# Folding the RMS scale and modulation into the router, gather and DFT operands, with rescheduled modulation fills and PE warm-up matmuls around both MoE layers

A Trainium2 kernel in Tile, reviewed for correctness before it was run.

## The reference

~~~python
import jax
import jax.numpy as jnp
from jax import lax
import numpy as np
D_MODEL = 1024
BATCH = 1
SEQ = 256
DEPTH = 2
GRID_W = 64
CTX_LEN = 256
HEAD_DIM = 64
NA_HEADS = 8
NA_WIDTH = NA_HEADS * HEAD_DIM
NA_WIN_ROWS = 8
NA_WIN_COLS = 16
NA_QBLOCK_COLS = 16
NA_KBLOCK_COLS = 2 * NA_WIN_COLS
LRU_WIDTH = D_MODEL // 2
LRU_BLOCKS = 8
LRU_BLOCK = LRU_WIDTH // LRU_BLOCKS
LRU_CONV_W = 4
LRU_C = 8.0
MIX_WIDTH = NA_WIDTH + LRU_WIDTH
MIX_IN_WIDTH = 3 * NA_WIDTH + 2 * LRU_WIDTH
FNET_GROUPS = 4
N_EXPERTS = 16
N_EXPERT_GROUPS = 4
EXPERTS_PER_GROUP = N_EXPERTS // N_EXPERT_GROUPS
TOP_K = 2
D_FF_EXPERT = 512
N_EVEN_LAYERS = (DEPTH + 1) // 2
N_ODD_LAYERS = DEPTH // 2
RMS_EPS = 1e-6
MASK_VALUE = -1e30
kernel_name = "hybrid_na_rglru_fnet_grouped_moe"
def rmsnorm(x, gain):
    xf = x.astype(jnp.float32)
    y = xf * lax.rsqrt(jnp.mean(xf * xf, axis=-1, keepdims=True) + RMS_EPS)
    return (y * gain.astype(jnp.float32)).astype(x.dtype)
def modulate(h, shift, scale):
    return h * (1 + scale) + shift
def na_tables(rows):
    kr = min(NA_WIN_ROWS, rows)
    r = np.arange(rows)
    row_start = np.clip(r - kr // 2, 0, rows - kr)
    key_rows = row_start[:, None] + np.arange(kr)
    ncb = GRID_W // NA_QBLOCK_COLS
    c0 = np.arange(ncb) * NA_QBLOCK_COLS
    kb = np.clip(c0 - NA_WIN_COLS // 2, 0, GRID_W - NA_KBLOCK_COLS)
    key_cols = kb[:, None] + np.arange(NA_KBLOCK_COLS)
    q_cols = c0[:, None] + np.arange(NA_QBLOCK_COLS)
    col_start = np.clip(q_cols - NA_WIN_COLS // 2, 0, GRID_W - NA_WIN_COLS)
    idx = (key_rows[:, None, :, None] * GRID_W + key_cols[None, :, None, :]).reshape(rows, ncb, kr * NA_KBLOCK_COLS)
    kc = key_cols[:, None, :]
    valid = (kc >= col_start[..., None]) & (kc < col_start[..., None] + NA_WIN_COLS)
    dr = key_rows - r[:, None] + (NA_WIN_ROWS - 1)
    dc = np.clip(kc - q_cols[..., None], 1 - NA_WIN_COLS, NA_WIN_COLS - 1) + (NA_WIN_COLS - 1)
    return idx.astype(np.int32), valid, dr, dc, kr
def neighbourhood_attention(q, k, v, k_ctx, v_ctx, rpb):
    B, N, H, dh = q.shape
    rows = N // GRID_W
    ncb = GRID_W // NA_QBLOCK_COLS
    idx, valid, dr, dc, kr = na_tables(rows)
    n_keys = kr * NA_KBLOCK_COLS
    bias = rpb.astype(jnp.float32)[:, dr[:, None, None, :, None], dc[None, :, :, None, :]]
    bias = jnp.where(valid[None, None, :, :, None, :], bias, MASK_VALUE)
    bias = bias.transpose(1, 0, 2, 3, 4, 5).reshape(rows, H, ncb, NA_QBLOCK_COLS, n_keys)
    q_rows = q.reshape(B, rows, ncb, NA_QBLOCK_COLS, H, dh).transpose(1, 0, 2, 3, 4, 5)
    def row_block(args):
        q_r, idx_r, bias_r = args
        k_g = jnp.take(k, idx_r, axis=1)
        v_g = jnp.take(v, idx_r, axis=1)
        s_win = jnp.einsum("bcqhd,bckhd->bhcqk", q_r, k_g, preferred_element_type=jnp.float32) + bias_r[None]
        s_ctx = jnp.einsum("bcqhd,bjhd->bhcqj", q_r, k_ctx, preferred_element_type=jnp.float32)
        p = jax.nn.softmax(jnp.concatenate([s_win, s_ctx], axis=-1), axis=-1).astype(v.dtype)
        return (jnp.einsum("bhcqk,bckhd->bcqhd", p[..., :n_keys], v_g)
                + jnp.einsum("bhcqj,bjhd->bcqhd", p[..., n_keys:], v_ctx))
    o = lax.map(row_block, (q_rows, jnp.asarray(idx), bias))
    return o.transpose(1, 0, 2, 3, 4, 5).reshape(B, N, H * dh)
def centred_depthwise_conv(x, w, b):
    T = x.shape[1]
    lo = LRU_CONV_W // 2
    xp = jnp.pad(x, ((0, 0), (lo, LRU_CONV_W - 1 - lo), (0, 0)))
    y = b
    for tap in range(LRU_CONV_W):
        y = y + w[tap] * xp[:, tap:tap + T]
    return y
def rglru_coeffs(xc, w_r, b_r, w_i, b_i, lam):
    B, T, W = xc.shape
    xb = xc.reshape(B, T, LRU_BLOCKS, LRU_BLOCK)
    r = jax.nn.sigmoid(jnp.einsum("bthi,hij->bthj", xb, w_r.astype(jnp.float32)).reshape(B, T, W) + b_r.astype(jnp.float32))
    i = jax.nn.sigmoid(jnp.einsum("bthi,hij->bthj", xb, w_i.astype(jnp.float32)).reshape(B, T, W) + b_i.astype(jnp.float32))
    log_a = -LRU_C * r * jax.nn.softplus(-lam.astype(jnp.float32))
    return jnp.exp(log_a), jnp.sqrt(-jnp.expm1(2.0 * log_a)) * (i * xc)
def linear_scan(a, b):
    def combine(left, right):
        return left[0] * right[0], right[0] * left[1] + right[1]
    return lax.associative_scan(combine, (a, b), axis=1)
def bidirectional_rglru(x_lat, x_ctx, w_r, b_r, w_i, b_i, lam):
    x_lat = x_lat.astype(jnp.float32)
    x_ctx = x_ctx.astype(jnp.float32)
    outs = []
    for d in range(2):
        a_c, b_c = rglru_coeffs(x_ctx, w_r[d], b_r[d], w_i[d], b_i[d], lam[d])
        a_l, b_l = rglru_coeffs(x_lat, w_r[d], b_r[d], w_i[d], b_i[d], lam[d])
        if d == 1:
            a_c, b_c, a_l, b_l = (jnp.flip(t, axis=1) for t in (a_c, b_c, a_l, b_l))
        h0 = linear_scan(a_c, b_c)[1][:, -1]
        a_prefix, h_l = linear_scan(a_l, b_l)
        h = h_l + a_prefix * h0[:, None, :]
        if d == 1:
            h = jnp.flip(h, axis=1)
        outs.append(h)
    return outs[0] + outs[1]
def grouped_moe(h, router_w, router_bias, w_gate, w_up, w_down):
    B, T, D = h.shape
    scores = jax.nn.sigmoid(jnp.einsum("btd,de->bte", h, router_w, preferred_element_type=jnp.float32))
    sel = scores + router_bias.astype(jnp.float32)
    grp = sel.reshape(B, T, N_EXPERT_GROUPS, EXPERTS_PER_GROUP)
    grp_score = lax.top_k(grp, TOP_K)[0].sum(-1)
    best = jnp.argmax(grp_score, axis=-1)
    in_group = (jnp.arange(N_EXPERTS) // EXPERTS_PER_GROUP)[None, None, :] == best[..., None]
    _, idx = lax.top_k(jnp.where(in_group, sel, -jnp.inf), TOP_K)
    w = jnp.take_along_axis(scores, idx, axis=-1)
    w = w / jnp.sum(w, axis=-1, keepdims=True)
    gates = jnp.sum(jax.nn.one_hot(idx, N_EXPERTS, dtype=jnp.float32) * w[..., None], axis=-2).astype(h.dtype)
    out = jnp.zeros_like(h)
    for e in range(N_EXPERTS):
        y = (jax.nn.silu(h @ w_gate[e]) * (h @ w_up[e])) @ w_down[e]
        out = out + gates[..., e:e + 1] * y
    return out
def setup_inputs(seed: int = 0) -> dict:
    key = jax.random.key(seed)
    keys = iter(jax.random.split(key, 32))
    D = D_MODEL
    def nrm(shape, scale):
        return jax.random.normal(next(keys), shape, jnp.float32) * scale
    x = nrm((BATCH, SEQ, D), 1.0)
    c = nrm((BATCH, D), 1.0)
    ctx = nrm((BATCH, CTX_LEN, D), 1.0)
    c_ctx = nrm((D,), 1.0)
    ada_w = nrm((DEPTH, D, 6 * D), 0.5 * D ** -0.5)
    ada_b = nrm((DEPTH, 6 * D), 0.02)
    norm_mix = 1.0 + nrm((DEPTH, D), 0.02)
    norm_ffn = 1.0 + nrm((DEPTH, D), 0.02)
    mix_w_in = nrm((N_EVEN_LAYERS, D, MIX_IN_WIDTH), D ** -0.5)
    mix_w_out = nrm((N_EVEN_LAYERS, MIX_WIDTH, D), MIX_WIDTH ** -0.5)
    na_q_norm = 1.0 + nrm((N_EVEN_LAYERS, HEAD_DIM), 0.02)
    na_k_norm = 1.0 + nrm((N_EVEN_LAYERS, HEAD_DIM), 0.02)
    na_rpb = nrm((N_EVEN_LAYERS, NA_HEADS, 2 * NA_WIN_ROWS - 1, 2 * NA_WIN_COLS - 1), 0.5)
    lru_conv_w = nrm((N_EVEN_LAYERS, LRU_CONV_W, LRU_WIDTH), LRU_CONV_W ** -0.5)
    lru_conv_b = nrm((N_EVEN_LAYERS, LRU_WIDTH), 0.02)
    lru_gate_r_w = nrm((N_EVEN_LAYERS, 2, LRU_BLOCKS, LRU_BLOCK, LRU_BLOCK), LRU_BLOCK ** -0.5)
    lru_gate_r_b = nrm((N_EVEN_LAYERS, 2, LRU_WIDTH), 0.02)
    lru_gate_i_w = nrm((N_EVEN_LAYERS, 2, LRU_BLOCKS, LRU_BLOCK, LRU_BLOCK), LRU_BLOCK ** -0.5)
    lru_gate_i_b = nrm((N_EVEN_LAYERS, 2, LRU_WIDTH), 0.02)
    a_pow_c = jax.random.uniform(next(keys), (N_EVEN_LAYERS, 2, LRU_WIDTH), jnp.float32, 0.9, 0.999)
    a0 = a_pow_c ** (1.0 / LRU_C)
    lru_lambda = jnp.log(a0) - jnp.log1p(-a0)
    fnet_w_out = nrm((N_ODD_LAYERS, D, D), D ** -0.5)
    router_w = nrm((D, N_EXPERTS), D ** -0.5)
    router_bias = nrm((N_EXPERTS,), 0.01)
    moe_w_gate = nrm((DEPTH, N_EXPERTS, D, D_FF_EXPERT), D ** -0.5)
    moe_w_up = nrm((DEPTH, N_EXPERTS, D, D_FF_EXPERT), D ** -0.5)
    moe_w_down = nrm((DEPTH, N_EXPERTS, D_FF_EXPERT, D), D_FF_EXPERT ** -0.5)
    return {"x": x, "c": c, "ctx": ctx, "c_ctx": c_ctx, "ada_w": ada_w, "ada_b": ada_b,
            "norm_mix": norm_mix, "norm_ffn": norm_ffn, "mix_w_in": mix_w_in, "mix_w_out": mix_w_out,
            "na_q_norm": na_q_norm, "na_k_norm": na_k_norm, "na_rpb": na_rpb,
            "lru_conv_w": lru_conv_w, "lru_conv_b": lru_conv_b,
            "lru_gate_r_w": lru_gate_r_w, "lru_gate_r_b": lru_gate_r_b,
            "lru_gate_i_w": lru_gate_i_w, "lru_gate_i_b": lru_gate_i_b, "lru_lambda": lru_lambda,
            "fnet_w_out": fnet_w_out, "router_w": router_w, "router_bias": router_bias,
            "moe_w_gate": moe_w_gate, "moe_w_up": moe_w_up, "moe_w_down": moe_w_down}
def reference(x, c, ctx, c_ctx, ada_w, ada_b, norm_mix, norm_ffn, mix_w_in, mix_w_out,
              na_q_norm, na_k_norm, na_rpb, lru_conv_w, lru_conv_b,
              lru_gate_r_w, lru_gate_r_b, lru_gate_i_w, lru_gate_i_b, lru_lambda,
              fnet_w_out, router_w, router_bias, moe_w_gate, moe_w_up, moe_w_down):
    B, N, D = x.shape
    silu_c = jax.nn.silu(c)
    silu_c_ctx = jax.nn.silu(c_ctx)
    def heads(t):
        return t.reshape(t.shape[0], t.shape[1], NA_HEADS, HEAD_DIM)
    for layer in range(DEPTH):
        li = layer // 2
        mod = silu_c @ ada_w[layer] + ada_b[layer]
        shift1, scale1, gate1, shift2, scale2, gate2 = jnp.split(mod[:, None, :], 6, axis=-1)
        h = modulate(rmsnorm(x, norm_mix[layer]), shift1, scale1)
        if layer % 2 == 0:
            mod_ctx = silu_c_ctx @ ada_w[layer, :, :2 * D] + ada_b[layer, :2 * D]
            h_ctx = modulate(rmsnorm(ctx, norm_mix[layer]), mod_ctx[:D], mod_ctx[D:])
            w_in = mix_w_in[li]
            q, k, v, xb, gb = jnp.split(h @ w_in, [NA_WIDTH, 2 * NA_WIDTH, 3 * NA_WIDTH, 3 * NA_WIDTH + LRU_WIDTH], axis=-1)
            k_c, v_c, xb_c = jnp.split(h_ctx @ w_in[:, NA_WIDTH:3 * NA_WIDTH + LRU_WIDTH], [NA_WIDTH, 2 * NA_WIDTH], axis=-1)
            q = rmsnorm(heads(q), na_q_norm[li]) * HEAD_DIM ** -0.5
            k = rmsnorm(heads(k), na_k_norm[li])
            k_c = rmsnorm(heads(k_c), na_k_norm[li])
            attn = neighbourhood_attention(q, k, heads(v), k_c, heads(v_c), na_rpb[li])
            xc_lat = centred_depthwise_conv(xb, lru_conv_w[li], lru_conv_b[li])
            xc_ctx = centred_depthwise_conv(xb_c, lru_conv_w[li], lru_conv_b[li])
            y = bidirectional_rglru(xc_lat, xc_ctx, lru_gate_r_w[li], lru_gate_r_b[li],
                                    lru_gate_i_w[li], lru_gate_i_b[li], lru_lambda[li])
            lru = jax.nn.gelu(gb) * y.astype(gb.dtype)
            mix = jnp.concatenate([attn, lru], axis=-1) @ mix_w_out[li]
        else:
            hg = h.astype(jnp.float32).reshape(B, N, FNET_GROUPS, D // FNET_GROUPS)
            f = jnp.fft.fft2(hg, axes=(1, 3), norm="ortho").real.reshape(B, N, D).astype(x.dtype)
            mix = f @ fnet_w_out[li]
        x = x + gate1 * mix
        h2 = modulate(rmsnorm(x, norm_ffn[layer]), shift2, scale2)
        x = x + gate2 * grouped_moe(h2, router_w, router_bias, moe_w_gate[layer], moe_w_up[layer], moe_w_down[layer])
    return x
_drawn_inputs = setup_inputs
def setup_inputs(seed=0):
    import zlib
    import numpy as np
    out = dict(_drawn_inputs(seed))
    spreads = {}
    factors = {'na_q_norm': 8.0,
     'na_k_norm': 8.0,
     'na_rpb': 3.162,
     'lru_gate_r_b': 24.829,
     'lru_gate_i_b': 4.668}
    for name, (base, spread) in spreads.items():
        noise = np.random.default_rng([zlib.crc32(name.encode()), seed]).standard_normal(out[name].shape)
        drawn = base * np.exp(spread * noise) if base else spread * noise
        out[name] = jnp.asarray(drawn.astype(out[name].dtype))
    for name, factor in factors.items():
        out[name] = (out[name] * factor).astype(out[name].dtype)
    return out
~~~

## The kernel before

This version passed the check below.

Parts that the change does not touch are left out, as marked.

~~~python
from collections import deque
from contextlib import ExitStack, nullcontext
import concourse.bass as bass
import concourse.tile as tile
from concourse import mybir
from concourse._compat import with_exitstack
F32 = mybir.dt.float32
F32R = mybir.dt.float32r
BF16 = mybir.dt.bfloat16
I32 = mybir.dt.int32
AF = mybir.ActivationFunctionType
ALU = mybir.AluOpType
AX = mybir.AxisListType
D = 1024
T = 256
NH = 8
NE = 16
CAP = 64
EPS = 1e-6
NEG = 1e30
NSLOT = 16
PRI = 50
LOW = 60
ADA = [(0, 4), (0, 5), (0, 6), (0, 7), (0, 8), (0, 9), (1, 0), (1, 2), (1, 1), (1, 3), (1, 6)]
FILL0 = [[(0, 10), (0, 11)], [(1, 4), (1, 5)], []]
FILL1 = [[(1, 10), (1, 11)], [], []]
GAP = [(1, j) for j in (7, 8, 9)]
ORDER = 'aaaQaBaaGaaVaapoa'
EK = 'ggggvggg'
EQ = 'vgvgvgvg'
EG = 'vgvgvgvg'
EV = 'ggvggvgg'
EO = 'ggvggvggvggvggvg'
EF = 'vvggggvggvvggvgg'
W_K = ('11111111', '00022220')
W_Q = ('00010000', '11311111')
W_G = ('00010000', '12221100', '00001111')
W_V = ('01001010', '00001321', '22220000')
HALVES = (0, 512, 1024)
CUTS = (0, 256, 512, 768, 1024)
class Chunk:
    def __init__(self, stream, name, src, by_cols=False):
        self.stream = stream
        self.name = name
        self.by_cols = by_cols
        self.src = [src[i] for i in range(2)]
        self.n = src.shape[2]
# ... lines 48 to 51 left out
    def __getitem__(self, index):
# ... lines 53 to 57 left out
        i, k = divmod(k, self.n)
        return self.part(i)[(slice(None), k, *cols)]
    def done(self, i):
        self.stream.give(self.keep(i))
# ... lines 62 to 66 left out
class Stream:
# ... lines 68 to 77 left out
    def add(self, items):
        for it in items:
            self.items.extend([(it, 0), (it, 1)] if isinstance(it, Chunk) else [it])
    def tile(self, s, name, dt=F32):
        return self.pool.tile([128, 2048], dt, tag=f"slot{s}", name=name)
    def alloc(self, chunk, i):
        s = self.free.popleft()
        self.where[chunk.name, i] = s, self.tile(s, f"slot{s}").rearrange("p (k f) -> p k f", k=chunk.n)
    def pump(self):
        while self.items:
            c, i, *cols = self.items[0]
            if not isinstance(c, Chunk):
                self.nc.sync.dma_start(out=c, in_=i)
            elif c.ready(i) or self.free:
                if not c.ready(i):
                    self.alloc(c, i)
                sl = (slice(None), slice(None), *cols)
                self.nc.sync.dma_start(out=c.part(i)[sl], in_=c.src[i][sl])
            else:
                break
            self.items.popleft()
# ... lines 99 to 127 left out
):
    nc = tc.nc
    ve, ac, te, gp = nc.vector, nc.scalar, nc.tensor, nc.gpsimd
    ENG = {"v": ve, "g": gp}
    const = ctx.enter_context(tc.tile_pool(name="const", bufs=1))
    slots = ctx.enter_context(tc.tile_pool(name="slots", bufs=1))
    data = ctx.enter_context(tc.tile_pool(name="data", bufs=1))
    tiny = ctx.enter_context(tc.tile_pool(name="tiny", bufs=1))
    ps = ctx.enter_context(tc.tile_pool(name="ps", bufs=4, space=bass.MemoryType.PSUM))
    def acc(name="acc"):
        return ps.tile([128, 512], F32, tag="acc", name=name)
    def wps(name="w"):
        return ps.tile([128, 512], F32, tag="w", name=name, bufs=3)
    def gps(name="g"):
        return ps.tile([128, 512], F32, tag="g", name=name, bufs=1)
    def buf(name, tag, size, bufs):
        return data.tile([128, size], F32, tag=tag, name=name, bufs=bufs)
    def t8k(name):
        return buf(name, "t8k", 2048, 2)
    def t4k(name):
        return buf(name, "t4k", 1024, 4)
    def t2k(name):
        return buf(name, "t2k", 520, 4)
    def t1k(name):
        return buf(name, "t1k", 256, 2)
    def a8(name, shape):
        return data.tile(shape, F32, tag="a8", name=name)
    def b8(name, shape):
        return data.tile(shape, F32, tag="b8", name=name)
    def tn(shape, name, dt=F32, bufs=1):
        return tiny.tile(shape, dt, tag=name, name=name, bufs=bufs)
# ... lines 159 to 176 left out
    WQ, WK, WV, WXB, WGB = range(5)
    s_h = [st.take() for _ in range(4)]
    smA = data.tile([94, 128], F32, tag="t1k", name="smA", bufs=2)
    smB = data.tile([96, 128], F32, tag="t1k", name="smB", bufs=2)
    cst = const.tile([128, 352], F32, name="cst")
    rw = const.tile([128, 8, 32], F32, name="rw")
    rb = const.tile([128, NE], F32, name="rb")
# ... lines 184 to 191 left out
    xt = data.tile([128, 2, D], F32, tag="x", name="xt")
# ... lines 193 to 219 left out
    cols = const.tile([128, 190], F32, name="cols")
# ... lines 221 to 234 left out
    sc32 = const.tile([128, 8, 32], F32, name="sc32")
    gp.memset(sc32, 0.0)
    ac.activation(sc32[:, :, 0:2], cols[:, 0:16].rearrange("p (k s) -> p k s", s=2), AF.Silu)
    qn8 = const.tile([128, 1], F32, name="qn8")
    ve.tensor_scalar(qn8, qn, 0.125, None, op0=ALU.mult)
    eps = const.tile([128, 1], F32, name="eps")
    ve.memset(eps, EPS)
    junk = const.tile([128, 1], F32, name="junk")
    cnt = const.tile([128, 2, 128], BF16, name="cnt")
# ... lines 244 to 247 left out
    modc = [const.tile([128, 48], F32, name=f"modc{l}") for l in range(2)]
    modx = const.tile([128, 16], F32, name="modx")
    a_col = {}
    def table(f, dep):
        return ac.activation(junk, dep, f, scale=0.0, bias=eps)
    def ada_te(l, parts, with_ctx=False, ps_=gps, after=None, used=None, late=False):
        p = ps_("gv")
        m = 32 * len(parts)
# ... lines 256 to 278 left out
    def ada_pe(l, j, ps_=gps, after=None):
        W = st.get(("a", l, j))
        return ada_te(l, [(W, q * 128, 4 * j + q) for q in range(4)], ps_=ps_, after=after, used=W.used)
    def ada_step(l, j):
        W = st.get(("a", l, j))
# ... lines 284 to 289 left out
    def split(dst_h, src, dst_l, eng):
        ac.activation(dst_h, src, AF.Copy)
        eng.tensor_tensor(dst_l, src, dst_h.bitcast(F32), op=ALU.subtract)
    def split_w(W, eng=gp):
        t = t4k("wp").bitcast(F32R)
        h, lo = t[:, 0:512], t[:, 512:1024]
# ... lines 296 to 302 left out
    def scale_col(name, mod, o, gain, s=slice(0, 8)):
        if name not in a_col:
            a_col[name] = const.tile([128, 8], F32, name=name)
# ... lines 306 to 308 left out
    def gate_rows(l, o):
# ... lines 310 to 313 left out
        g = data.tile([128, D], F32, tag="gate", name="gate")
# ... lines 315 to 318 left out
        return g
    def rms_scale(src, dst, tb):
        ss = tn([128, 1], "ss", bufs=2)
        jk = t2k("jk")[:, 0:512].bitcast(BF16)
# ... lines 323 to 344 left out
    spm8 = const.tile([128, 8], F32, name="spm8")
    sp4 = const.tile([128, 8], F32, name="sp4c")
# ... lines 347 to 363 left out
    h4 = [st.tile(s, "h", F32R).rearrange("p (k t) -> p k t", k=4) for s in s_h]
# ... lines 365 to 371 left out
    def transposed(k):
# ... lines 373 to 376 left out
        return p
    def modulate(ps_):
        ks = sorted(ps_)
        s = slice(ks[0], ks[-1] + 1)
# ... lines 381 to 418 left out
    bg = [st.tile(s, "bg") for s in s_bg]
# ... lines 420 to 438 left out
    kT, qg = (st.tile(s, "kq") for s in s_kq)
# ... lines 440 to 461 left out
    def gemm(W, step, on):
        w = {k: split_w(W[:, k], ENG[on[k]]) for k in range(2)}
        for k in range(8):
# ... lines 465 to 468 left out
            yield
    def evacuate(ps_, dsts):
        with tc.high_priority(PRI):
            for t, (p, dst) in enumerate(zip(ps_, dsts)):
                if t % 2:
                    ve.tensor_copy(dst, p)
                else:
                    ac.activation(dst, p, AF.Copy)
    def head_norm(ps_, dstT, gain):
        n = len(ps_)
        ss = tn([128, 4, 8], "hs", bufs=2)
# ... lines 480 to 497 left out
    yl = data.tile([128, D], F32, tag="gate", name="yl")
    yv = yl.rearrange("p (b t) -> p b t", b=4)
    class Recurrence:
# ... lines 501 to 515 left out
        def scan(self):
            d, R, I = self.d, self.R, self.I
            A = b8("A", [128, 4, 512])
# ... lines 519 to 609 left out
    def scores(us):
        for u in us:
            s_of[u] = wps("s")
        for c in range(2):
            for u in us:
                h, tb = units[u]
                r = slice(64 * (h % 2), 64 * (h % 2) + 64)
                te.matmul(out=s_of[u][:, c * 256:(c + 1) * 256], lhsT=qT[r, h // 2, tb * 128:(tb + 1) * 128],
                          rhs=kT[r, h // 2, c * 256:(c + 1) * 256], start=(c == 0), stop=(c == 1))
    def softmax(u):
# ... lines 620 to 622 left out
        ve.tensor_tensor(sl, sl, bias_t[h // 4][:, h % 4, 2 - 2 * tb:6 - 2 * tb, :], op=ALU.add)
        mx = tn([128, 1], "mx", bufs=4)
        ve.tensor_reduce(mx, s, axis=AX.X, op=ALU.max, negate=True)
        P = t2k("P")[:, 0:512]
        sm = tn([128, 1], "sm", bufs=4)
        ac.activation(P, s, AF.Exp, bias=mx, accum_out=sm)
        P_of[u] = P, sm
    def probs(u):
        P, sm = P_of[u]
        ve.reciprocal(sm, sm)
        ve.tensor_scalar(P, P, sm, None, op0=ALU.mult)
    def probs_t(u):
# ... lines 635 to 637 left out
        P, _ = P_of.pop(u)
        w = wps("pt")
        for c in range(4):
            te.transpose(w[:, c * 128:(c + 1) * 128], P[:, c * 128:(c + 1) * 128], ident)
        ac.activation(PT_of[h][:, :, tb * 128:(tb + 1) * 128], w.rearrange("p (c t) -> p c t", c=4), AF.Copy)
    def weighted(h):
        av = gps("av")
        for c in range(4):
            for i in range(2):
# ... lines 647 to 649 left out
    def attention():
        n = len(units)
        for u in range(n + 4):
            if u < n and u % 2 == 0:
                scores((u, u + 1))
            if u == n - 1:
# ... lines 656 to 663 left out
            if 0 <= u - 3 < n:
                probs_t(u - 3)
            if u >= 4 and (u - 4) % 4 == 3:
                weighted(units[u - 4][0] - 1)
            yield
    def add_gated(p, gate, tb, c, eng=ve):
        n = c.stop - c.start
        m = t2k("gm")
        ve.tensor_tensor(m[:, 0:n], p, gate[:, c], op=ALU.mult)
        eng.tensor_tensor(xt[:, tb, c], xt[:, tb, c], m[:, 0:n], op=ALU.add)
    def project(srcH, srcL, W, order, on):
        p = [acc("mix") for _ in range(4)]
        steps = [(k, h) for k in order for h in range(2)]
        def piece(i):
# ... lines 678 to 682 left out
        w = {i: piece(i) for i in range(2)}
        for i, (k, h) in enumerate(steps):
            if i + 2 < 16:
                w[i + 2] = piece(i + 2)
            if i < 14:
                for tb in range(2):
                    c = slice(tb * 128, (tb + 1) * 128)
                    mm3(p[tb * 2 + h], (srcH[:, k, c], srcL[:, k, c]), w[i], i < 2, False)
            elif i == 15:
                for tb in range(2):
                    c = slice(tb * 128, (tb + 1) * 128)
                    for h in range(2):
                        mm3(p[tb * 2 + h], (srcH[:, k, c], srcL[:, k, c]), w[14 + h], False, True)
            yield p
    att = Task(attention())
    cat = Task(cat_rec())
    mix = project(catH, catL, lambda h: st.get(("wo", h)), (4, 5, 6, 7, 0, 1, 2, 3), EO)
    for u in range(20):
        att()
        if u < 6:
            side(1)
        if u < 4:
            cat()
        elif u < 18:
            mp = next(mix)
    side(99)
    att(99)
    gate = gate_rows(0, 16)
    for mp in mix:
        pass
    by_hand.close()
    def normed(p4, gate, into=None):
        xn = t8k("xn").rearrange("p (t c) -> p t c", t=2) if into is None else into
        table(AF.Sqrt, p4[0][:, 0:1])
        for tb in range(2):
            for h in range(2):
                add_gated(p4[tb * 2 + h], gate, tb, slice(h * 512, (h + 1) * 512))
            last = rms_scale(xt, xn, tb)
        return xn, last
    def moe(l, xn, store):
        a2 = scale_col(f"a2_{l}", modc[l], 32, g_ffn[l])
        b2 = modc[l][:, 24:32]
        pre = table(AF.Sigmoid, xn[:, 1, 0:1])
        fins = fill(l, 0, pre)
        h2T = t8k("h2T").rearrange("p (k t) -> p k t", k=8)
        for kk in range(4):
            p = wps("tp")
            for i in range(4):
                k = 2 * kk + i // 2
                at = te.transpose(p[:, i * 128:(i + 1) * 128], xn[:, i % 2, k * 128:(k + 1) * 128], ident)
            for i in range(2):
                k = 2 * kk + i
                pv = p[:, i * 256:(i + 1) * 256]
                if i:
                    ve.tensor_scalar(h2T[:, k], pv, a2[:, k:k + 1], b2[:, k:k + 1], op0=ALU.mult, op1=ALU.add)
                else:
                    ac.activation(h2T[:, k], pv, AF.Identity, scale=a2[:, k:k + 1], bias=b2[:, k:k + 1])
        for f in fins:
            f()
        lg = wps("lg")
        last = ac.activation(junk, h2T[:, 6, 0:1], AF.Sigmoid, scale=0.0, bias=eps)
        for k in range(8):
            q = slice(32 * (k % 4), 32 * (k % 4) + 32)
            at = te.matmul(out=lg[q, 0:T], lhsT=rw[:, k, :], rhs=h2T[:, k, :], start=(k < 4), stop=(k >= 4))
        lr = t1k("lr")
        ve.tensor_copy(lr, lg[:, 0:T])
        lv = lg[:, T:T + 32].rearrange("p (t e) -> p t e", t=2)
        for tb in range(2):
            at = te.matmul(out=lv[:, tb], lhsT=lr[:, tb * 128:(tb + 1) * 128], rhs=pick, start=True, stop=True)
        sc = tn([128, 2, NE], "sc")
        ac.activation(sc, lv, AF.Sigmoid)
        pre = table(AF.Silu, sc[:, 0, 0:1])
        with tc.issue_after(at.ins):
            fins = fill(l, 1, pre)
        xh = b8("xh", [128, 2, D]).bitcast(F32R)
        xl = a8("xl", [128, 2, D]).bitcast(F32R)
        with tc.issue_after(last.ins):
            for tb in range(2):
                ac.activation(xh[:, tb], xn[:, tb], AF.Copy)
        for tb in range(2):
            gp.tensor_tensor(xl[:, tb], xn[:, tb], xh[:, tb].bitcast(F32), op=ALU.subtract)
        sel = tn([128, 2, NE], "sel")
        ve.tensor_tensor(sel, sc, rb[:, None, :].to_broadcast([128, 2, NE]), op=ALU.add)
        def place(val, n, name):
            d = buf("cmp", "gva", 512, 1)[:, 0:128].rearrange("p (n a b) -> p n a b", a=4, b=4)[:, 0:n]
            ve.tensor_tensor(d, val[:, :, None, :].to_broadcast([128, n, 4, 4]),
                             val[:, :, :, None].to_broadcast([128, n, 4, 4]), op=ALU.subtract)
            ve.tensor_tensor(d, d, ties[:, None].to_broadcast([128, n, 4, 4]), op=ALU.is_gt)
            r = tn([128, n, 4], name)
            ve.reduce_sum(r.rearrange("p n c -> p (n c)"), d.rearrange("p n c i -> p (n c) i"), axis=AX.X)
            return r
        sv = sel.rearrange("p t (g e) -> p (t g) e", e=4)
        pe = place(sv, 8, "pe")
        top = tn([128, 8, 4], "top")
        ve.scalar_tensor_tensor(top, pe, 2.0, sv, op0=ALU.is_lt, op1=ALU.mult)
        gs = tn([128, 2, 4], "gs")
        ve.reduce_sum(gs.rearrange("p t g -> p (t g)"), top, axis=AX.X)
        pg = place(gs, 2, "pg")
        ing = tn([128, 8], "ing")
        ve.tensor_scalar(ing, pg.rearrange("p t g -> p (t g)"), 0.0, None, op0=ALU.is_equal)
        oh = tn([128, 2, NE], "oh", BF16)
        ve.scalar_tensor_tensor(oh.rearrange("p t (g e) -> p (t g) e", e=4), pe, 2.0,
                                ing[:, :, None].to_broadcast([128, 8, 4]), op0=ALU.is_lt, op1=ALU.mult)
        rk = wps("rk")
        te.matmul(out=rk[:, 0:32], lhsT=cnt[:, 0], rhs=oh.rearrange("p t e -> p (t e)"), start=True, stop=False)
        te.matmul(out=rk[:, 16:32], lhsT=cnt[:, 1], rhs=oh[:, 0], start=False, stop=True)
        te.matmul(out=rk[:, 32:48], lhsT=cnt[:, 1], rhs=oh[:, 0], start=True, stop=False)
        te.matmul(out=rk[:, 32:48], lhsT=cnt[:, 1], rhs=oh[:, 1], start=False, stop=True)
        gates = tn([128, 2, NE], "gates")
        ve.tensor_tensor(gates, sc, oh, op=ALU.mult)
        sg = tn([128, 2], "sg")
        ve.reduce_sum(sg, gates, axis=AX.X)
        ve.reciprocal(sg, sg)
        ve.tensor_tensor(gates, gates, sg[:, :, None].to_broadcast([128, 2, NE]), op=ALU.mult)
        rank = tn([128, 2, NE], "rank")
        ve.scalar_tensor_tensor(rank, rk[:, 0:32].rearrange("p (t e) -> p t e", t=2), 1.0, oh, op0=ALU.add, op1=ALU.mult)
        cm = tn([128, 1], "cm")
        ve.reduce_max(cm, rk[:, 32:48], axis=AX.X)
        ci = tn([128, 1], "ci", I32)
        ve.tensor_copy(ci, cm)
        over = tn([128, 2, NE], "over")
        at = ve.scalar_tensor_tensor(over, rank, float(CAP), gates, op0=ALU.is_gt, op1=ALU.mult)
        with tc.issue_after(at.ins):
            for f in fins:
                f()
        sg_of = {}
        def gather(b):
            e = 4 * b
            S = t2k("S")[:, 0:512].bitcast(F32R)
            s4 = S.rearrange("p (t e c) -> p t e c", t=2, e=4)
            ve.tensor_tensor(s4, iota1[:, None, None, :].to_broadcast([128, 2, 4, 64]),
                             rank[:, :, e:e + 4, None].to_broadcast([128, 2, 4, 64]), op=ALU.is_equal)
            xg = t8k("xg").rearrange("p (k c) -> p k c", k=8)
            for kk in range(4):
                if kk == 2:
                    yield xg
                p = wps("xg")
                for i in range(2):
                    k = 2 * kk + i
                    n = 0
                    for xx in (xh, xl):
                        for tb in range(2):
                            at_xg[0] = te.matmul(out=p[:, i * 256:(i + 1) * 256], lhsT=xx[:, tb, k * 128:(k + 1) * 128],
                                                 rhs=S[:, tb * 256:(tb + 1) * 256], start=(n == 0), stop=(n == 3))
                            n += 1
                for i in range(2):
                    k = 2 * kk + i
                    pv = p[:, i * 256:(i + 1) * 256]
                    if i:
                        ve.tensor_scalar(xg[:, k], pv, a2[:, k:k + 1], b2[:, k:k + 1], op0=ALU.mult, op1=ALU.add)
                    else:
                        ac.activation(xg[:, k], pv, AF.Identity, scale=a2[:, k:k + 1], bias=b2[:, k:k + 1])
            SG = buf("SG", "gva", 512, 1)
            gp.tensor_tensor(SG.rearrange("p (t e c) -> p t e c", t=2, e=4), s4.bitcast(F32),
                             gates[:, :, e:e + 4, None].to_broadcast([128, 2, 4, 64]), op=ALU.mult)
            sg_of[b] = SG
            yield xg
        def half(i):
            return slice(64 * i, 64 * i + 64)
        yacc = [acc("ya") for _ in range(4)]
        at_xg = [None]
        xg = [*gather(0)][-1]
        with tc.issue_after(at_xg[0].ins):
            fins = fill(l, 2)
        pend = None
        def scatter(p, yH, yL, ST, tbs=(0, 1)):
            for tb in tbs:
                for h in range(2):
                    for n, y in enumerate((yH, yL)):
                        te.matmul(out=yacc[tb * 2 + h], lhsT=ST[:, tb * 128:(tb + 1) * 128], rhs=y[:, h * 512:(h + 1) * 512],
                                  start=(p == 0 and n == 0), stop=(n == 1 and p == (6 if store else 7)))
        def finish(c, yH, yL, ST):
            n = c.stop - c.start
            w = wps("z")
            z = [w[:, tb * n:tb * n + n] for tb in range(2)]
            for tb in range(2):
                for i, y in enumerate((yH, yL)):
                    te.matmul(out=z[tb], lhsT=ST[:, tb * 128:(tb + 1) * 128], rhs=y[:, c], start=(i == 0), stop=(i == 1))
            for tb in range(2):
                add_gated(z[tb], gate, tb, c)
                (nc.sync, nc.scalar)[tb].dma_start(out=out[tb * 128:(tb + 1) * 128, c], in_=xt[:, tb, c])
        def up(p, xg):
            i0 = 2 * (p % 2)
            gu = [wps("g"), wps("u")]
            for n, q in zip("gu", gu):
                W = [st.get((n, l, 2 * p + i)) for i in range(2)]
                for k in range(8):
# ... lines 870 to 872 left out
                    for i in range(2):
                        W[i].used(k)
            act = t2k("act")[:, 0:512]
            ac.activation(act, gu[0], AF.Silu)
            ve.tensor_tensor(act, act, gu[1], op=ALU.mult)
            w = gps("st")
            for tb in range(2):
                te.transpose(w[:, tb * 128:(tb + 1) * 128], sg_of[p // 2][:, tb * 256 + i0 * 64:tb * 256 + i0 * 64 + 128], ident)
            gcol = tn([128, 1], "gcol", bufs=2)
            ve.reduce_sum(gcol, w[:, 0:256], axis=AX.X)
            ST = t1k("ST").bitcast(F32R)
            ve.tensor_scalar(ST, w[:, 0:256], 0.0, None, op0=ALU.is_gt)
            return p, act, gcol, ST
        def transposed_act(act):
            w = gps("at")
            for q in range(4):
                te.transpose(w[:, q * 128:(q + 1) * 128], act[:, q * 128:(q + 1) * 128], ident)
            aT = t2k("aT")[:, 0:512]
            ve.tensor_copy(aT, w)
            return aT
        def down(p, aT, gcol, ST, between=()):
# ... lines 894 to 896 left out
            W = [st.get(("d", l, 2 * p + i)) for i in range(2)]
# ... lines 898 to 900 left out
            for n, c in enumerate(cs):
                dn = wps("dn")[:, 0:c.stop - c.start]
                for fc in range(4):
                    for i in range(2):
                        te.matmul(out=dn[half(i), :], lhsT=aT[:, fc * 128 + 64 * i:fc * 128 + 64 * i + 64],
                                  rhs=W[i][:, fc, c], start=(fc == 0), stop=(fc == 3))
                ac.activation(yH[:, c], dn, AF.Copy, scale=gcol)
                ve.scalar_tensor_tensor(yL[:, c], dn, gcol, yH[:, c].bitcast(F32), op0=ALU.mult, op1=ALU.subtract)
                if between:
                    between.pop(0)()
                elif last:
                    finish(cs[n - 1], yH, yL, ST)
                if c.stop % 512 == 0:
                    for i in range(2):
                        W[i].done(c.start // 512)
            if last:
                finish(cs[-1], yH, yL, ST)
            return p, yH, yL, ST
        with tc.manual_schedule(engines={mybir.EngineType.PE}):
            for p in range(6 if store else 8):
                if p == 2:
                    scatter(*pend)
                    pend = None
                    gate = gate_rows(l, 40)
                    overflow(l, ci, over, xh, xl, a2, b2, gate)
                u = up(p, xg)
                if p == 0:
                    for f in fins:
                        f()
                if pend:
                    scatter(*pend, (0,))
                if p < 6 and p % 2 == 0:
                    nxt = gather(p // 2 + 1)
                if p < 6 and not pend:
                    xg_ = next(nxt)
                act_t = transposed_act(u[1])
                if pend:
                    scatter(*pend, (1,))
                    if p < 6:
                        xg_ = next(nxt)
                if p == 5 and l == 0:
                    load_dft()
                pend = down(u[0], act_t, *u[2:])
                if p % 2 == 1 and p < 7:
                    xg = xg_
            if store:
                u6 = up(6, xg)
                scatter(*pend)
# ... lines 949 to 952 left out
                def others():
                    scatter(*pend)
                    for i in (0, 2, 1, 3):
                        add_gated(yacc[i], gate, i // 2, slice(i % 2 * 512, i % 2 * 512 + 512), gp)
                down(7, t7[0], *u7[2:], between=[others])
            else:
                scatter(*pend)
        return yacc, gate
    def overflow(l, ci, over, xh, xl, a2, b2, gate):
        n = nc.values_load(ci[0:1, 0:1], min_val=0, max_val=T)
        with tc.If(n > CAP):
            h2T = t8k("oh").rearrange("p (k t) -> p k t", k=8)
            for tb in range(2):
                for q in range(2):
                    xs = t2k("ox")[:, 0:512]
                    c = slice(q * 512, (q + 1) * 512)
                    ve.tensor_tensor(xs, xh[:, tb, c].bitcast(F32), xl[:, tb, c].bitcast(F32), op=ALU.add)
                    p = wps("ot")
                    for i in range(4):
                        te.transpose(p[:, i * 128:(i + 1) * 128], xs[:, i * 128:(i + 1) * 128], ident)
                    for i in range(4):
                        k = q * 4 + i
                        ve.tensor_scalar(h2T[:, k, tb * 128:(tb + 1) * 128], p[:, i * 128:(i + 1) * 128],
                                         a2[:, k:k + 1], b2[:, k:k + 1], op0=ALU.mult, op1=ALU.add)
            for e in range(NE):
                for f in range(4):
                    fs = slice(f * 128, (f + 1) * 128)
                    p = wps("og")
                    for j, src in enumerate((moe_g, moe_u)):
                        W = t4k("ow").rearrange("p (k f) -> p k f", k=8)
                        for i in range(2):
                            nc.gpsimd.dma_start(out=W[:, 4 * i:4 * i + 4], in_=src[l, e, i, :, :, fs])
                        for k in range(8):
                            te.matmul(out=p[:, j * 256:(j + 1) * 256], lhsT=W[:, k], rhs=h2T[:, k], start=(k == 0), stop=(k == 7))
                    a = t1k("oa")
                    ac.activation(a, p[:, 0:256], AF.Silu)
                    ve.tensor_tensor(a, a, p[:, 256:512], op=ALU.mult)
                    for h in range(2):
                        c = slice(h * 512, (h + 1) * 512)
                        Wd = t2k("owd")[:, 0:512]
                        nc.gpsimd.dma_start(out=Wd, in_=moe_d[l, e, h, :, f])
                        for tb in range(2):
                            y = wps("oy")
                            te.matmul(out=y, lhsT=a[:, tb * 128:(tb + 1) * 128], rhs=Wd, start=True, stop=True)
                            m = t2k("om")[:, 0:512]
                            ve.scalar_tensor_tensor(m, y, over[:, tb, e:e + 1], gate[:, c], op0=ALU.mult, op1=ALU.mult)
                            ve.tensor_tensor(xt[:, tb, c], xt[:, tb, c], m, op=ALU.add)
    def fill(l, n, after=None):
        return [ada_pe(*a, ps_=(gps, wps)[i], after=after) for i, a in enumerate((FILL0, FILL1)[l][n])]
    def load_dft():
        dts.append(t2k("dft")[:, 0:514].rearrange("p (t c) -> p t c", t=2))
        st.items.appendleft((dts[0], dft))
        st.pump()
    dts = []
    xn, _ = normed(mp, gate)
    yacc, gate = moe(0, xn, False)
    fins = [ada_pe(*a, ps_=(gps, wps, wps)[i]) for i, a in enumerate(GAP)]
    xn, last = normed(yacc, gate, a8("xn", [128, 2, D]))
    with tc.issue_after(last.ins):
        for f in fins:
            f()
    dt = dts[0]
    a1 = scale_col("a1_1", modc[1], 8, g_mix[1])
    b16 = const.tile([128, 8], F32, name="b16")
    ve.tensor_scalar(b16, modc[1][:, 0:8], 16.0, None, op0=ALU.mult)
    Y = t8k("Y").rearrange("p (k c) -> p k c", k=8)
    for cb in range(8):
        p = wps("f1")
        for tb in range(2):
            te.matmul(out=p[:, 0:257], lhsT=xn[:, tb, cb * 128:(cb + 1) * 128], rhs=dt[:, tb], start=(tb == 0), stop=(tb == 1))
        y = Y[:, cb]
        ve.tensor_scalar(y[:, 0:129], p[:, 0:129], a1[:, cb:cb + 1], None, op0=ALU.mult)
        ve.tensor_tensor(y[:, 0:1], y[:, 0:1], b16[:, cb:cb + 1], op=ALU.add)
        ac.activation(y[:, 129:256], p[:, 130:257], AF.Copy, scale=a1[:, cb:cb + 1])
    fH = b8("fH", [128, 8, T]).bitcast(F32R)
    fL = a8("fL", [128, 8, T]).bitcast(F32R)
    for gp2 in range(2):
        Yg = Y[:, 4 * gp2:4 * gp2 + 4].rearrange("p (g b) c -> p g b c", g=2)
        pc, pn, pq = acc("pc"), acc("pn"), acc("pq")
        c3 = pc[:, 0:258].rearrange("p (g t) -> p g t", g=2)
        n3 = pn[:, 0:258].rearrange("p (g t) -> p g t", g=2)
        q3 = pq[:, 0:254].rearrange("p (g t) -> p g t", g=2)
        for b in range(2):
            k = dict(start=(b == 0), stop=(b == 1))
            te.matmul(out=q3, lhsT=dt[:, b, 129:257], rhs=Yg[:, :, b, 129:256], **k)
            te.matmul(out=c3, lhsT=dt[:, b, 0:128], rhs=Yg[:, :, b, 0:129], **k)
            te.matmul(out=n3[0:32], lhsT=dt[:, b, 128:160], rhs=Yg[:, :, b, 0:129], **k)
        qs = t2k("qs")[:, 0:254].rearrange("p (g t) -> p g t", g=2)
        ac.activation(qs, q3, AF.Copy)
        fm = [t2k("fm")[:, 0:512].rearrange("p (g t) -> p g t", g=2) for _ in range(2)]
        for i, (first, second) in enumerate(((ALU.subtract, ALU.add), (ALU.add, ALU.subtract))):
            f = fm[i]
            ac.activation(f[:, :, 0:129:128], c3[:, :, 0:129:128], AF.Copy)
            ve.tensor_tensor(f[:, :, 1:128], c3[:, :, 1:128], qs, op=first)
            ve.tensor_tensor(f[:, :, 255:128:-1], c3[:, :, 1:128], qs, op=second)
            if i:
                ac.activation(f[0:1, :, 0:129], n3[0:1], AF.Copy)
                ac.activation(f[0:1, :, 255:128:-1], n3[0:1, :, 1:128], AF.Copy)
            fh, fl = (z.rearrange("p (g m) t -> p g m t", m=2)[:, 2 * gp2:2 * gp2 + 2, i] for z in (fH, fL))
            split(fh, f, fl, ve)
    gate = gate_rows(1, 16)
    for mp in project(fH, fL, lambda h: st.get(("fw", h)), range(8), EF):
        pass
    xn, _ = normed(mp, gate)
    moe(1, xn, True)
def lay_out(x, c, ctx, c_ctx, ada_w, ada_b, norm_mix, norm_ffn, mix_w_in, mix_w_out, na_q_norm, na_k_norm, na_rpb,
            lru_conv_w, lru_conv_b, lru_gate_r_w, lru_gate_r_b, lru_gate_i_w, lru_gate_i_b, lru_lambda,
            fnet_w_out, router_w, router_bias, moe_w_gate, moe_w_up, moe_w_down):
    import numpy as np
    f = np.float32
    r = {}
    r["x_in"] = np.asarray(x)[0]
    r["ctx_in"] = np.asarray(ctx)[0]
    r["ada_w"] = np.asarray(ada_w).reshape(2, 2, 4, 128, 12, 512).transpose(0, 4, 1, 3, 2, 5)
    r["w_in"] = np.asarray(mix_w_in)[0].reshape(2, 4, 128, 5, 512).transpose(3, 0, 2, 1, 4)
    r["w_out"] = np.asarray(mix_w_out)[0].reshape(2, 2, 2, 128, D).transpose(0, 1, 3, 2, 4)
    order = np.concatenate([np.arange(129), np.arange(255, 128, -1)])
    r["fnet_w"] = np.asarray(fnet_w_out)[0].reshape(4, 256, D)[:, order]
    r["fnet_w"] = r["fnet_w"].reshape(2, 2, 2, 128, D).transpose(0, 1, 3, 2, 4)
    r["moe_g"] = np.asarray(moe_w_gate).reshape(2, NE, 2, 4, 128, 512).transpose(0, 1, 2, 4, 3, 5)
    r["moe_u"] = np.asarray(moe_w_up).reshape(2, NE, 2, 4, 128, 512).transpose(0, 1, 2, 4, 3, 5)
    r["moe_d"] = np.asarray(moe_w_down).reshape(2, NE, 4, 128, 2, 512).transpose(0, 1, 4, 3, 2, 5)
    cc = np.stack([np.asarray(c)[0].reshape(8, 128), np.asarray(c_ctx).reshape(8, 128)], axis=1).reshape(16, 128)
    rows = [cc, np.asarray(norm_mix).reshape(16, 128), np.asarray(norm_ffn).reshape(16, 128),
            np.asarray(lru_conv_b)[0].reshape(4, 128), np.asarray(lru_conv_w)[0].reshape(16, 128),
            np.asarray(lru_gate_r_b)[0].reshape(8, 128), np.asarray(lru_gate_i_b)[0].reshape(8, 128),
            np.asarray(lru_lambda)[0].reshape(8, 128),
            np.tile(np.asarray(na_q_norm)[0], 2)[None], np.tile(np.asarray(na_k_norm)[0], 2)[None],
            np.asarray(ada_b).reshape(96, 128)]
    r["small"] = np.concatenate(rows, axis=0)
    gw = np.stack([np.asarray(lru_gate_r_w)[0], np.asarray(lru_gate_i_w)[0]])
    gw = gw.reshape(2, 2, 4, 2, 64, 64).transpose(3, 4, 0, 1, 2, 5).reshape(128, 2, 2, 4, 64)
# ... lines 1085 to 1100 left out
    i4 = np.arange(4)
    cst = np.zeros((128, 352), f)
    cst[:, 0:128] = np.eye(128)
    cst[:, 128:256] = 1.0
    cst[:, 256:320] = np.arange(1, 65)
    cst[:, 320:336] = np.where(i4[None] < i4[:, None], f(-1.2e-38), f(0)).reshape(16)
    cst[:, 336:352] = p[:, None] % 32 == np.arange(16)[None]
    r["tri"] = (p[:, None] < p[None]).astype(f)
    r["consts"] = cst
    n = np.arange(256)
    ang = 2.0 * np.pi * ((n[:, None] * n[None]) % 256) / 256.0
    m = np.concatenate([np.cos(ang)[:, :129], np.sin(ang)[:, :128]], axis=1) / 16.0
    r["dft"] = m.astype(f).reshape(2, 128, 257).transpose(1, 0, 2)
    return {k: np.ascontiguousarray(a) for k, a in r.items()}
def kernel(**inputs):
# ... lines 1116 to 1119 left out
    from concourse.bass_utils import run_bass_kernel_spmd as _run
    nc = _bacc.Bacc("TRN2", target_bir_lowering=False, num_devices=1)
    arrays = {f"in_{n}_dram": a for n, a in lay_out(**inputs).items()}
    args = {n[3:-5]: nc.dram_tensor(n, a.shape, _mybir.dt.from_np(a.dtype), kind="ExternalInput").ap() for n, a in arrays.items()}
    o = nc.dram_tensor("out_0_dram", (T, D), F32, kind="ExternalOutput").ap()
    with _tile.TileContext(nc) as tc:
        hybrid_layers(tc, out=o, **args)
    r = _run(nc, [arrays], core_ids=[0])
    return _np.asarray(r.results[0]["out_0_dram"]).reshape(1, T, D)
~~~

## The change

The normalised activation is no longer materialised. `add_mix` leaves the residual in `xt` and returns a per-token factor `r`, which is applied in the router logits, in the hi/lo split `xh`/`xl`, and in a row-scaled copy of the DFT matrix. The router uses weights premultiplied by the modulation scale, plus a constant row for the shift, so its matmuls can start from raw transposes of `xt` before `r` is ready. Dummy matmuls keep the PE clock up where it would otherwise idle, and the layer-1 modulation fill moves later in the MoE prologue.

~~~diff
--- before.py
+++ after.py
@@ -22,9 +22,9 @@
 PRI = 50
 LOW = 60
 ADA = [(0, 4), (0, 5), (0, 6), (0, 7), (0, 8), (0, 9), (1, 0), (1, 2), (1, 1), (1, 3), (1, 6)]
 FILL0 = [[(0, 10), (0, 11)], [(1, 4), (1, 5)], []]
-FILL1 = [[(1, 10), (1, 11)], [], []]
+FILL1 = [[], [(1, 10), (1, 11)], []]
 GAP = [(1, j) for j in (7, 8, 9)]
 ORDER = 'aaaQaBaaGaaVaapoa'
 EK = 'ggggvggg'
 EQ = 'vgvgvgvg'
@@ -710,58 +710,74 @@
     gate = gate_rows(0, 16)
     for mp in mix:
         pass
     by_hand.close()
-    def normed(p4, gate, into=None):
-        xn = t8k("xn").rearrange("p (t c) -> p t c", t=2) if into is None else into
+    def warm(n):
+        p = gps("warm")
+        for _ in range(n):
+            te.matmul(out=p[:, 0:352], lhsT=ones, rhs=cst, start=True, stop=True)
+    def add_mix(p4, gate):
         table(AF.Sqrt, p4[0][:, 0:1])
-        for tb in range(2):
-            for h in range(2):
-                add_gated(p4[tb * 2 + h], gate, tb, slice(h * 512, (h + 1) * 512))
-            last = rms_scale(xt, xn, tb)
-        return xn, last
-    def moe(l, xn, store):
+        ss = tn([128, 2, 2], "ssq")
+        for h in range(2):
+            c = slice(h * 512, (h + 1) * 512)
+            for tb in range(2):
+                add_gated(p4[tb * 2 + h], gate, tb, c)
+                jk = t2k("jk")[:, 0:256].bitcast(BF16)
+                ac.activation(jk, xt[:, tb, c], AF.Square, accum_out=ss[:, tb, h:h + 1])
+        r = tn([128, 2], "rr", bufs=2)
+        ve.tensor_tensor(r, ss[:, :, 0], ss[:, :, 1], op=ALU.add)
+        ac.activation(r, r, AF.Sqrt, scale=1.0 / D, bias=eps)
+        last = ve.reciprocal(r, r)
+        return r, last
+    def moe(l, r, store):
         a2 = scale_col(f"a2_{l}", modc[l], 32, g_ffn[l])
         b2 = modc[l][:, 24:32]
-        pre = table(AF.Sigmoid, xn[:, 1, 0:1])
+        w2 = rw[:, :, 16:32]
+        ve.tensor_tensor(w2, rw[:, :, 0:16], a2[:, :, None].to_broadcast([128, 8, 16]), op=ALU.mult)
+        bw = t2k("bw")[:, 0:128]
+        ve.tensor_tensor(bw.rearrange("p (k e) -> p k e", k=8), rw[:, :, 0:16],
+                         b2[:, :, None].to_broadcast([128, 8, 16]), op=ALU.mult)
+        cp = gps("cp")
+        te.matmul(out=cp[:, 0:128], lhsT=ones, rhs=bw, start=True, stop=True)
+        crow = tn([128, NE], "crow")
+        ve.reduce_sum(crow, cp[:, 0:128].rearrange("p (k e) -> p e k", k=8), axis=AX.X)
+        pre = table(AF.Sigmoid, r[:, 0:1])
         fins = fill(l, 0, pre)
-        h2T = t8k("h2T").rearrange("p (k t) -> p k t", k=8)
+        if not fins:
+            warm(5)
+        xT = t8k("xT").rearrange("p (k t) -> p k t", k=8)
+        lg = acc("lg")
+        lv = lg[:, 0:32].rearrange("p (t e) -> p t e", t=2)
         for kk in range(4):
             p = wps("tp")
             for i in range(4):
                 k = 2 * kk + i // 2
-                at = te.transpose(p[:, i * 128:(i + 1) * 128], xn[:, i % 2, k * 128:(k + 1) * 128], ident)
-            for i in range(2):
-                k = 2 * kk + i
-                pv = p[:, i * 256:(i + 1) * 256]
-                if i:
-                    ve.tensor_scalar(h2T[:, k], pv, a2[:, k:k + 1], b2[:, k:k + 1], op0=ALU.mult, op1=ALU.add)
-                else:
-                    ac.activation(h2T[:, k], pv, AF.Identity, scale=a2[:, k:k + 1], bias=b2[:, k:k + 1])
+                te.transpose(p[:, i * 128:(i + 1) * 128], xt[:, i % 2, k * 128:(k + 1) * 128], ident)
+            pv = p.rearrange("p (k t) -> p k t", k=2)
+            if kk % 2:
+                ve.tensor_copy(xT[:, 2 * kk:2 * kk + 2], pv)
+            else:
+                ac.activation(xT[:, 2 * kk:2 * kk + 2], pv, AF.Copy)
+        for k in range(8):
+            for tb in range(2):
+                at = te.matmul(out=lv[:, tb], lhsT=xT[:, k, tb * 128:(tb + 1) * 128], rhs=w2[:, k],
+                               start=(k == 0 and tb == 0), stop=(k == 7 and tb == 1))
         for f in fins:
             f()
-        lg = wps("lg")
-        last = ac.activation(junk, h2T[:, 6, 0:1], AF.Sigmoid, scale=0.0, bias=eps)
-        for k in range(8):
-            q = slice(32 * (k % 4), 32 * (k % 4) + 32)
-            at = te.matmul(out=lg[q, 0:T], lhsT=rw[:, k, :], rhs=h2T[:, k, :], start=(k < 4), stop=(k >= 4))
-        lr = t1k("lr")
-        ve.tensor_copy(lr, lg[:, 0:T])
-        lv = lg[:, T:T + 32].rearrange("p (t e) -> p t e", t=2)
-        for tb in range(2):
-            at = te.matmul(out=lv[:, tb], lhsT=lr[:, tb * 128:(tb + 1) * 128], rhs=pick, start=True, stop=True)
-        sc = tn([128, 2, NE], "sc")
-        ac.activation(sc, lv, AF.Sigmoid)
-        pre = table(AF.Silu, sc[:, 0, 0:1])
         with tc.issue_after(at.ins):
             fins = fill(l, 1, pre)
         xh = b8("xh", [128, 2, D]).bitcast(F32R)
         xl = a8("xl", [128, 2, D]).bitcast(F32R)
-        with tc.issue_after(last.ins):
-            for tb in range(2):
-                ac.activation(xh[:, tb], xn[:, tb], AF.Copy)
         for tb in range(2):
-            gp.tensor_tensor(xl[:, tb], xn[:, tb], xh[:, tb].bitcast(F32), op=ALU.subtract)
+            ac.activation(xh[:, tb], xt[:, tb], AF.Copy, scale=r[:, tb:tb + 1])
+            ve.scalar_tensor_tensor(xl[:, tb], xt[:, tb], r[:, tb:tb + 1], xh[:, tb].bitcast(F32),
+                                    op0=ALU.mult, op1=ALU.subtract)
+        sc = tn([128, 2, NE], "sc")
+        for tb in range(2):
+            ve.scalar_tensor_tensor(sc[:, tb], lv[:, tb], r[:, tb:tb + 1], crow, op0=ALU.mult, op1=ALU.add)
+        ac.activation(sc, sc, AF.Sigmoid)
+        table(AF.Silu, sc[:, 0, 0:1])
         sel = tn([128, 2, NE], "sel")
         ve.tensor_tensor(sel, sc, rb[:, None, :].to_broadcast([128, 2, NE]), op=ALU.add)
         def place(val, n, name):
             d = buf("cmp", "gva", 512, 1)[:, 0:128].rearrange("p (n a b) -> p n a b", a=4, b=4)[:, 0:n]
@@ -787,8 +803,9 @@
         te.matmul(out=rk[:, 0:32], lhsT=cnt[:, 0], rhs=oh.rearrange("p t e -> p (t e)"), start=True, stop=False)
         te.matmul(out=rk[:, 16:32], lhsT=cnt[:, 1], rhs=oh[:, 0], start=False, stop=True)
         te.matmul(out=rk[:, 32:48], lhsT=cnt[:, 1], rhs=oh[:, 0], start=True, stop=False)
         te.matmul(out=rk[:, 32:48], lhsT=cnt[:, 1], rhs=oh[:, 1], start=False, stop=True)
+        warm(3)
         gates = tn([128, 2, NE], "gates")
         ve.tensor_tensor(gates, sc, oh, op=ALU.mult)
         sg = tn([128, 2], "sg")
         ve.reduce_sum(sg, gates, axis=AX.X)
@@ -1003,24 +1020,24 @@
         dts.append(t2k("dft")[:, 0:514].rearrange("p (t c) -> p t c", t=2))
         st.items.appendleft((dts[0], dft))
         st.pump()
     dts = []
-    xn, _ = normed(mp, gate)
-    yacc, gate = moe(0, xn, False)
-    fins = [ada_pe(*a, ps_=(gps, wps, wps)[i]) for i, a in enumerate(GAP)]
-    xn, last = normed(yacc, gate, a8("xn", [128, 2, D]))
-    with tc.issue_after(last.ins):
-        for f in fins:
-            f()
+    r, _ = add_mix(mp, gate)
+    yacc, gate = moe(0, r, False)
+    warm(8)
+    r, _ = add_mix(yacc, gate)
     dt = dts[0]
+    dr = t2k("dr")[:, 0:514].rearrange("p (t c) -> p t c", t=2)
+    for tb in range(2):
+        ve.tensor_scalar(dr[:, tb], dt[:, tb], r[:, tb:tb + 1], None, op0=ALU.mult)
     a1 = scale_col("a1_1", modc[1], 8, g_mix[1])
     b16 = const.tile([128, 8], F32, name="b16")
     ve.tensor_scalar(b16, modc[1][:, 0:8], 16.0, None, op0=ALU.mult)
     Y = t8k("Y").rearrange("p (k c) -> p k c", k=8)
     for cb in range(8):
         p = wps("f1")
         for tb in range(2):
-            te.matmul(out=p[:, 0:257], lhsT=xn[:, tb, cb * 128:(cb + 1) * 128], rhs=dt[:, tb], start=(tb == 0), stop=(tb == 1))
+            te.matmul(out=p[:, 0:257], lhsT=xt[:, tb, cb * 128:(cb + 1) * 128], rhs=dr[:, tb], start=(tb == 0), stop=(tb == 1))
         y = Y[:, cb]
         ve.tensor_scalar(y[:, 0:129], p[:, 0:129], a1[:, cb:cb + 1], None, op0=ALU.mult)
         ve.tensor_tensor(y[:, 0:1], y[:, 0:1], b16[:, cb:cb + 1], op=ALU.add)
         ac.activation(y[:, 129:256], p[:, 130:257], AF.Copy, scale=a1[:, cb:cb + 1])
@@ -1052,10 +1069,10 @@
             split(fh, f, fl, ve)
     gate = gate_rows(1, 16)
     for mp in project(fH, fL, lambda h: st.get(("fw", h)), range(8), EF):
         pass
-    xn, _ = normed(mp, gate)
-    moe(1, xn, True)
+    r, _ = add_mix(mp, gate)
+    moe(1, r, True)
 def lay_out(x, c, ctx, c_ctx, ada_w, ada_b, norm_mix, norm_ffn, mix_w_in, mix_w_out, na_q_norm, na_k_norm, na_rpb,
             lru_conv_w, lru_conv_b, lru_gate_r_w, lru_gate_r_b, lru_gate_i_w, lru_gate_i_b, lru_lambda,
             fnet_w_out, router_w, router_bias, moe_w_gate, moe_w_up, moe_w_down):
     import numpy as np
~~~

## The check

The check is the build for the chip, then a run in the instruction-level simulator with its race detector on. The run must end, and the outputs must be finite and agree with the reference within bounds. The ways it can end:

A. it passes
B. a data race: two accesses to the same memory (SBUF, PSUM or DRAM) that nothing orders, a PSUM bank conflict among them
C. a semaphore race: a wait that different increments can meet, or an increment or clear that is not ordered with a wait and can change what the wait sees
D. deadlock or hang: instructions wait on each other for ever, whether the build finds the cycle, the simulator stops, or the run times out
E. NaN or inf turns up in an output or on the way
F. wrong values: finite, but they differ from the reference by more than the check allows
G. a read of memory that was never written or still holds another tile's data, or an access out of bounds
H. the build refuses the kernel: no space, an operand or instruction that the hardware rules do not allow, or a check of the builder such as low-precision accumulation
I. the chip stops the program with an error

## The review, before the run

**Router algebra.** The logits should be r·(xt @ (a2·rw)) + b2 @ rw.
- `w2` holds a2·rw. `cp` sums `bw` over partitions through `ones`, and `crow` sums over k.
- `scalar_tensor_tensor(sc[:, tb], lv[:, tb], r[:, tb:tb + 1], crow, ...)` combines them, with one PSUM input only. This is sound.
- The `tp` bank holds (k, tb) as (i//2, i%2), which matches `p.rearrange("p (k t) -> p k t", k=2)`.

**PSUM group in `lg`.** Two column ranges share a bank and only the first matmul has start. The Trainium skill's PSUM page allows this: the later group finds its bits clear and overwrites. `scores` already uses the same idiom. `lg` takes one of four `acc` slots after the mix tiles are read, and it is released by `sc` before `yacc` needs all four.

**`gps`, one slot.**
- `cp` is read before `fill(l, 0)`.
- `warm(3)` is coded while the `fill(l, 1)` tile still awaits its `fins`. Those wait only for `over`, which needs `rk` and not `warm`.
- This stretch is outside `manual_schedule`, so the scheduler can place the `fins` first. There is no cycle.
- The warm tile is never read, and its operands are finite.

**`t2k`, four slots.** `dft` and `dr` are live together through the first DFT stage. Afterwards `dft`, `qs` and two `fm` make four. `jk` at 256 fp32 gives 512 bf16, which matches the half row.

**Split and DFT.**
- `xh` is Copy with scale `r`, and `xl` is xt·r − xh. `down` uses the same pattern for `yH`/`yL`.
- `dr` scales token rows, so xt.T @ dr equals xn.T @ dft. The second stage still reads the unscaled `dt`.
- `ssq`, `rr` and the writes to `xt` are ordered by tracked dependencies.

**Modulation columns: least trusted.** Each `ada_pe(l, j)` covers columns 4j to 4j+3 of `modc[l]`, going by its parts `4 * j + q`. For layer 1 the producers are:
- `ADA`: j = 0, 1, 2, 3, 6, giving columns 0–15 and 24–27.
- `FILL0[1]`: j = 4, 5, giving columns 16–23.
- `FILL1[1]`: j = 10, 11, giving columns 40–47. Moving these later is safe, because `gate_rows(l, 40)` runs at p == 2, after the `fins`.
- `GAP`: j = 7, 8, 9, giving columns 28–39. The old code computed these in `fins = [ada_pe(*a, ...) for i, a in enumerate(GAP)]`. The change deletes that line and its `fins` loop, and puts `warm(8)` in their place.

`fill` reads only `FILL0` and `FILL1`. `GAP` remains defined, but the visible code no longer consumes it. A second consumer in the unchanged part is implausible, since it would have computed and freed the same chunks twice in the version that passed.

`moe(1)` opens with `scale_col("a2_1", modc[1], 32, g_ffn[1])` and `b2 = modc[l][:, 24:32]`. All eight a2 columns and the upper four b2 columns therefore have no writer. `modc` is a `const` tile with its own space, and nothing visible initialises it, so the simulator holds NaN there. `a2` becomes NaN, then `w2`, `lg`, `sc`, `gates` and `xg`, and finally the output. Layer 0 is unaffected, because j = 6 to 9 of layer 0 are in `ADA`.

**Stream slots.** If the three `GAP` chunks are still queued, their six halves are never given back, leaving ten of 16 slots. `up` and `down` each need at most four live halves at a time. The tail with two pairs in hand needs at most about eight. No stall is expected.

**Build risk.** `ones` is defined in code not shown, presumably `cst[:, 128:256]`.

The fault is an unwritten read. Such bytes are NaN-filled rather than refused, so the expected first symptom is a non-finite value. A report naming the unwritten read itself is the close alternative.

Chances: A 6%, B 1%, C 1%, D 4%, E 46%, F 3%, G 31%, H 7%, I 1%.

Forecast: E

## The result

The version read memory that it had not written, or went out of bounds.

~~~text
RuntimeError: Attempt to read data for sbuf tensor modc1_141 (id: 33) accessed memory that's uninitialized
~~~

## The repair

A later version passed the same check. Against the failing version:

~~~diff
--- before.py
+++ after.py
@@ -1017,20 +1017,23 @@
     def fill(l, n, after=None):
         return [ada_pe(*a, ps_=(gps, wps)[i], after=after) for i, a in enumerate((FILL0, FILL1)[l][n])]
     def load_dft():
         dts.append(t2k("dft")[:, 0:514].rearrange("p (t c) -> p t c", t=2))
         st.items.appendleft((dts[0], dft))
         st.pump()
     dts = []
     r, _ = add_mix(mp, gate)
     yacc, gate = moe(0, r, False)
-    warm(8)
-    r, _ = add_mix(yacc, gate)
+    fins = [ada_pe(*a, ps_=(gps, wps, wps)[i]) for i, a in enumerate(GAP)]
+    r, last = add_mix(yacc, gate)
+    with tc.issue_after(last.ins):
+        for f in fins:
+            f()
     dt = dts[0]
     dr = t2k("dr")[:, 0:514].rearrange("p (t c) -> p t c", t=2)
     for tb in range(2):
         ve.tensor_scalar(dr[:, tb], dt[:, tb], r[:, tb:tb + 1], None, op0=ALU.mult)
     a1 = scale_col("a1_1", modc[1], 8, g_mix[1])
     b16 = const.tile([128, 8], F32, name="b16")
     ve.tensor_scalar(b16, modc[1][:, 0:8], 16.0, None, op0=ALU.mult)
     Y = t8k("Y").rearrange("p (k c) -> p k c", k=8)
     for cb in range(8):
~~~

## Why

**The fault.** The change removed the only visible place where three blocks of layer 1's modulation are computed. Before it, between the two MoE layers, the kernel ran:

`fins = [ada_pe(*a, ps_=(gps, wps, wps)[i]) for i, a in enumerate(GAP)]`

and called the results in `for f in fins: f()` after `normed`. The change replaced these lines with `warm(8)` and `r, _ = add_mix(yacc, gate)`. `GAP = [(1, j) for j in (7, 8, 9)]` stays at the top of the file, but no visible line uses it any more. `fill` indexes only `(FILL0, FILL1)[l][n]`.

**The arithmetic.** `ada_pe(l, j)` passes `4 * j + q` for q = 0 to 3, so block j supplies columns 4j to 4j+3 of the 48-column tile `modc[l]`. For layer 1, after the change:

- `ADA` has j = 0, 1, 2, 3, 6: columns 0–15 and 24–27.
- `FILL0` has j = 4, 5: columns 16–23.
- `FILL1` has j = 10, 11: columns 40–47.
- Nothing supplies j = 7, 8, 9: columns 28–39.

The readers of layer 1's columns, in code order, are:

- `scale_col("a1_1", modc[1], 8, g_mix[1])`, columns 8–15: written.
- `modc[1][:, 0:8]` for `b16`: written.
- `gate_rows(1, 16)`, columns 16–23: written.
- In `moe(1, r, True)`, `scale_col(f"a2_{l}", modc[l], 32, g_ffn[l])`, columns 32–39: none written.
- `b2 = modc[l][:, 24:32]`, read in the product for `bw` and later in `gather` and `overflow`: columns 28–31 not written.
- `gate_rows(l, 40)` in the same call, columns 40–47: written.

The message names `modc1_141`, the tile made as `name=f"modc{l}"` with l = 1. That matches the `a2` and `b2` reads. In the reference, these columns are `scale2` and the upper half of `shift2` of layer 1.

**The repair.** It restores the `ada_pe` list over `GAP` and the loop that calls `fins`. It also keeps `add_mix`'s second result as `last`, to place what the `fins` issue on the Vector engine after the reciprocal through `tc.issue_after(last.ins)`. The list and the loop give columns 28–39 a writer, and Tile then orders the readers behind it. This is a cure: real modulation values are computed, and the later version agreed with the reference. The `issue_after` line sets the place of the work in the schedule; the writes themselves come from the list and the loop.

Removing `warm(8)` does not supply the missing columns. Its matmuls write a PSUM tile that nothing reads. Whether `warm(8)` could stay beside the restored lines is not run.

The rest of the change stands unchanged in the version that passed: `add_mix`, the folded router, the split scaled by `r`, `dr`, `warm(5)`, `warm(3)` and the moved `FILL1` entry. None of it fails this check once the columns are written.

**Not settled.** The message gives no column and no instruction. With no writer of its columns to wait for, the `a2` read may also be scheduled early (the `bw` read still waits for block 6 and for a `t2k` slot), so the message does not show how far the run had got. The bodies of `scale_col`, `gate_rows`, `ada_te` and `ada_step` are left out in whole or in part; their column ranges are inferred from their arguments and from the reference's six-way split.

## On a chip

It would do harm on a chip: the scale and half of the shift before layer 1's MoE would be whatever bytes those SBUF columns held, so routing and output would be wrong, perhaps with no error. This rests on the code, where nothing visible computes these values; no run on a chip is shown.

## The review in hindsight

The review named the cause but chose another letter. The deciding step was to list the producers of `modc[1]` block by block and set them against the readers. That left columns 28–39 without a writer and led to the deleted `GAP` line, which the repair restores.

The step that went wrong is the last: "Such bytes are NaN-filled rather than refused, so the expected first symptom is a non-finite value." It assumed that the read itself would go through and that a NaN derived from it, in `a2`, `w2` or the logits, would be what was reported. The run stopped on the read itself, with "accessed memory that's uninitialized". The read of `modc[1]` comes before every value derived from it, so a checker that sees the read reports it first. The review did hold this as "the close alternative" at 31% against 46%. The kernel's code alone could not settle which of the two reports would appear.

Of the other concerns it closed, the shared bank in `lg`, the single `gps` slot and the moved `FILL1` entry are all still present in the version that passed. Its estimate of the stream slots with the `GAP` chunks left queued is not tested there, because the restored lines take those chunks.

## What to carry to other kernels

When a change removes or moves work that was placed in a gap to fill time, check whether that work also produced values. For a tile written in pieces by several schedules, list each piece's columns and its writer, and compare them with every reader's slice. A table that is still defined but that no visible line uses, like `GAP` here, is a warning. If a read has no writer, the simulator may report the read itself before any NaN reaches an output, as it did here; nothing shown says that a chip would report it.
